# A change to a kernel

A Trainium2 kernel in raw Bass. Each change is traced through the code before it is run; then its result is given, and at the end why.

## The inputs

From the reference program:

~~~python
D_MODEL = 1024
BATCH = 1
SEQ = 256
DEPTH = 2
N_MIXERS = 2
N_RG_LAYERS = (DEPTH + 1) // 2
N_AT_LAYERS = DEPTH // 2
NORM_EPS = 1e-6
LRU_WIDTH = D_MODEL
LRU_N_BLOCKS = 4
LRU_BLOCK_W = LRU_WIDTH // LRU_N_BLOCKS
CONV_WIDTH = 4
LRU_C = 8.0
A_MIN, A_MAX = 0.9, 0.999
ATT_WIDTH = D_MODEL
N_HEADS = 8
HEAD_DIM = ATT_WIDTH // N_HEADS
ROT_DIM = HEAD_DIM // 4
ROPE_THETA = 500000.0
MOBA_BLOCK = 256
MOBA_TOPK = 3
Q_CHUNK = 16
kernel_name = "hybrid_rglru_moba_gated"
_drawn_inputs = setup_inputs
def setup_inputs(seed: int = 0) -> dict:
    key = jax.random.key(seed)
    ks = jax.random.split(key, 20)
    na, nb = N_RG_LAYERS, N_AT_LAYERS
    f32 = jnp.float32
    def nrm(k, shape, fan_in):
        return jax.random.normal(k, shape, f32) * (fan_in ** -0.5)
    a_c = jax.random.uniform(ks[9], (na, LRU_WIDTH), f32, A_MIN, A_MAX)
    a0 = a_c ** (1.0 / LRU_C)
    lam = jnp.log(a0) - jnp.log1p(-a0)
    return {
        "x": jax.random.normal(ks[0], (BATCH, SEQ, D_MODEL), f32),
        "rg_norm": 1.0 + 0.02 * jax.random.normal(ks[1], (na, D_MODEL), f32),
        "rg_w_in": nrm(ks[2], (na, D_MODEL, 2 * LRU_WIDTH), D_MODEL),
        "rg_conv_w": nrm(ks[3], (na, CONV_WIDTH, LRU_WIDTH), CONV_WIDTH),
        "rg_conv_b": 0.01 * jax.random.normal(ks[4], (na, LRU_WIDTH), f32),
        "rg_w_rgate": nrm(ks[5], (na, LRU_N_BLOCKS, LRU_BLOCK_W, LRU_BLOCK_W), LRU_BLOCK_W),
        "rg_b_rgate": 0.01 * jax.random.normal(ks[6], (na, LRU_N_BLOCKS, LRU_BLOCK_W), f32),
        "rg_w_igate": nrm(ks[7], (na, LRU_N_BLOCKS, LRU_BLOCK_W, LRU_BLOCK_W), LRU_BLOCK_W),
        "rg_b_igate": 0.01 * jax.random.normal(ks[8], (na, LRU_N_BLOCKS, LRU_BLOCK_W), f32),
        "rg_lambda": lam,
        "rg_w_out": nrm(ks[10], (na, LRU_WIDTH, D_MODEL), LRU_WIDTH),
        "at_norm": 1.0 + 0.02 * jax.random.normal(ks[11], (nb, D_MODEL), f32),
        "at_w_in": nrm(ks[12], (nb, D_MODEL, 4 * ATT_WIDTH), D_MODEL),
        "at_w_out": nrm(ks[13], (nb, ATT_WIDTH, D_MODEL), ATT_WIDTH),
        "final_norm": 1.0 + 0.02 * jax.random.normal(ks[14], (D_MODEL,), f32),
    }
def setup_inputs(seed=0):
    import zlib
    import numpy as np
    out = dict(_drawn_inputs(seed))
    spreads = {}
    factors = {'rg_norm': 6.063,
     'rg_b_rgate': 8.0,
     'rg_b_igate': 8.0,
     'at_norm': 8.0,
     'final_norm': 2.879}
    for name, (base, spread) in spreads.items():
        noise = np.random.default_rng([zlib.crc32(name.encode()), seed]).standard_normal(out[name].shape)
        drawn = base * np.exp(spread * noise) if base else spread * noise
        out[name] = __import__('jax').numpy.asarray(drawn.astype(out[name].dtype))
    for name, factor in factors.items():
        out[name] = (out[name] * factor).astype(out[name].dtype)
    return out
~~~

## The kernel

This version passes the check below. Parts that the changes do not touch are left out, as marked.

~~~python
from contextlib import ExitStack
import numpy as np
import concourse.bass as bass
from concourse import mybir
from concourse.alu_op_type import AluOpType as ALU
D = 1024
T = 256
P = 128
KT = D // P
WARM = 20
NPIECE = 4
TT = T // P
NR = 4
CW = D // NR
HT = CW // P
TAPS = 4
ROT = 32
HALF = ROT // 2
EPS = 1e-6
SCALE = float(P) ** -0.5
NTERM = 8
NCONST = TAPS + 4
CHUNK = KT * CW
GCHUNK = HT * 2 * CW
S_XQ, S_GK, S_RV, S_OG, S_O2 = range(5)
NSLOT = 5
F32, F32R, BF16 = mybir.dt.float32, mybir.dt.float32r, mybir.dt.bfloat16
ACT = mybir.ActivationFunctionType
AX = mybir.AxisListType.X
def build(nc, x_t, w_xq, w_gk, w_ri, w_v, w_og, w_o2, consts, tables, out_t):
    ctx = ExitStack()
    with ctx:
        def sb(name, cols, dt=F32):
            return ctx.enter_context(nc.sbuf_tensor(name, [P, cols], dt))
        def sem(name):
            return ctx.enter_context(nc.semaphore(name))
        raw = [sb(f"raw{j}", CHUNK) for j in range(NSLOT)]
        whi = [sb(f"whi{j}", CHUNK, F32R) for j in range(NSLOT)]
        wlo = [sb(f"wlo{j}", CHUNK, F32R) for j in range(NSLOT)]
        xt = sb("xt", KT * T)
        hhi, hlo = sb("hhi", KT * T, F32R), sb("hlo", KT * T, F32R)
        sq = sb("sq", KT * T)
        cg = sb("cg", (NCONST + 3) * KT)
        tab = sb("tab", 2 * P + 2 * TT * HALF)
        ones = sb("ones", P)
        ssum = sb("ssum", T)
        ssum2 = sb("ssum2", T)
        xn, gs = sb("xn", HT * T), sb("gs", HT * T)
        zeros = sb("zeros", 2 * T, BF16)
        warm = sb("warm", 1)
# ... lines 51 to 61 left out
        tr, ti, tg = sb("tr", HT * T), sb("ti", HT * T), sb("tg", HT * T)
        av, a2 = sb("av", HT * T), sb("a2", HT * T)
        mv, ix = sb("mv", HT * T), sb("ix", HT * T)
        uu, hh = sb("uu", HT * T), sb("hh", HT * T)
        sg, yy = sb("sg", HT * T), sb("yy", HT * T)
        yhi, ylo = sb("yhi", HT * T, F32R), sb("ylo", HT * T, F32R)
        qk = sb("qk", TT * 4 * P)
        rt, vv = mv, ix
        qT, kT = tr, ti
        pr = sb("pr", HT * 3 * P)
        pT = sb("pT", HT * 3 * P)
        mx, nb, rs, rc = (sb(n, HT * TT) for n in ("mx", "nb", "rs", "rc"))
        def psum(name):
            return ctx.enter_context(nc.psum_tensor(name, [P, 2 * T], F32))
        W = [psum(f"work{i}") for i in range(4)]
        A = [psum(f"acc{i}") for i in range(4)]
        def v3(t, n, m, at=0):
            return t[:, at:at + n * m].rearrange("p (n m) -> p n m", n=n)
        def f(t):
            return t.bitcast(F32)
        con, gn = cg[:, 0:NCONST * KT], cg[:, NCONST * KT:]
        idm, rp = tab[:, 0:2 * P], tab[:, 2 * P:]
        g_rg, g_at, g_fin = (gn[:, i * KT:(i + 1) * KT] for i in range(3))
        cos_t, sin_t = (rp[:, i * TT * HALF:(i + 1) * TT * HALF] for i in range(2))
        ident, mask = idm[:, 0:P], idm[:, P:2 * P]
        sums_before = (0, KT // 2 - 1, KT // 2 - 1 + KT - 1, KT - 2 + KT - 1)
        raw_in = [sem(f"raw_in{j}") for j in range(NSLOT)]
        x_in = [sem(f"x_in{c}") for c in range(NPIECE)]
        w0_in = [sem(f"w0_in{c}") for c in range(2)]
        hi_rdy = [sem(f"hi_rdy{j}") for j in range(NSLOT)]
        lo_rdy = [sem(f"lo_rdy{j}") for j in range(NSLOT)]
        used = [sem(f"used{j}") for j in range(NSLOT)]
        (c_in, i_in, half_hi, half_lo, diag_rdy, rb_done, rb_rdy, const_rdy, sq_rdy, ss_done, std_rdy, h_hi, h_lo, c4_rdy, ssum_step, gn_rdy, xn_rdy, lam_abs, lam_step, hb_rdy, e_lam,
         zero_done, con_v_rdy, cb_v_rdy, i_done, out_done, xc_init, conv_step, xchi_rdy,
         xclo_rdy, tr_rdy, ti_rdy, tg_rdy, a_rdy, a2_rdy, a2c_rdy, m_rdy, ix_rdy, u_rdy, scan_rdy, sg_rdy, y_rdy,
         yhi_rdy, ylo_rdy, x1_rdy, rtok_rdy, q_rdy, k_rdy, v_rdy, rope_m, rope_rdy, t_done,
         qT_rdy, kT_rdy, s_done, masked, mx_rdy, nb_rdy, exp_rdy, rc_rdy, pr_rdy, pT_done, pT_a,
         pT_v, o_done, out_w, out_rdy, xg_rdy, ssum2_step, pool_out, pool_waited, tg1_rdy) = (sem(n) for n in (
             "c_in i_in half_hi half_lo diag_rdy rb_done rb_rdy const_rdy sq_rdy ss_done std_rdy h_hi h_lo c4_rdy ssum_step gn_rdy xn_rdy lam_abs lam_step hb_rdy e_lam "
             "zero_done con_v_rdy cb_v_rdy i_done out_done xc_init conv_step xchi_rdy "
             "xclo_rdy tr_rdy ti_rdy tg_rdy a_rdy a2_rdy a2c_rdy m_rdy ix_rdy u_rdy scan_rdy sg_rdy y_rdy "
             "yhi_rdy ylo_rdy x1_rdy rtok_rdy q_rdy k_rdy v_rdy rope_m rope_rdy t_done "
             "qT_rdy kT_rdy s_done masked mx_rdy nb_rdy exp_rdy rc_rdy pr_rdy pT_done pT_a "
             "pT_v o_done out_w out_rdy xg_rdy ssum2_step pool_out pool_waited tg1_rdy").split())
        block = ctx.enter_context(nc.Block())
        @block.sync
        def _(sp):
            def load(j, n, dram, at, words=CHUNK, first=False):
                if not first:
                    sp.wait_ge(hi_rdy[j], n)
                    sp.wait_ge(lo_rdy[j], n)
                sp.dma_start(raw[j][:, 0:words],
                             dram[bass.ds(at, 1), :, :].rearrange("a p c -> p (a c)")).then_inc(raw_in[j], 16)
            for c in range(NPIECE):
                w = slice(c * KT * T // NPIECE, (c + 1) * KT * T // NPIECE)
# ... lines 117 to 121 left out
            load(S_RV, 0, w_ri, 0, GCHUNK, first=True)
            sp.dma_start(tab[:, :], tables).then_inc(i_in, 16)
            load(S_XQ, 1, w_xq, 1)
            load(S_GK, 1, w_gk, 1)
# ... lines 126 to 153 left out
        @block.gpsimd
        def _(pool):
            pool.memset(zeros[:, :], 0.0).then_inc(const_rdy, 1)
            pool.memset(ones[:, :], 1.0).then_inc(const_rdy, 1)
            pool.memset(eps[:, :], EPS).then_inc(const_rdy, 1)
            pool.memset(minus1[:, :], -1.0).then_inc(const_rdy, 1)
            ts, tt = pool.tensor_scalar, pool.tensor_tensor
            pool.wait_ge(c_in, 16)
            L8 = NR * HT
            con3 = v3(con, L8, NCONST)
            lam_in = con3[:, :, NCONST - 1]
            L = [lam[:, i * L8:(i + 1) * L8] for i in range(6)]
            steps = 0
            def chain(ins):
                nonlocal steps
                steps += 1
                ins.then_inc(lam_step, 1)
                pool.wait_ge(lam_step, steps)
            ts(v3(half_b, L8, 2), con3[:, :, TAPS + 1:TAPS + 3], 0.5, None, ALU.mult).then_inc(hb_rdy, 1)
            chain(ts(L[5], lam_in, 0.0, None, ALU.min))
            chain(ts(L[2], lam_in, 0.0, None, ALU.max))
            tt(L[0], L[5], L[2], ALU.subtract).then_inc(lam_abs, 1)
            def log_sigmoid():
                pool.wait_ge(e_lam, 1)
                e = L[1]
                chain(ts(L[2], e, 2.0, None, ALU.add))
# ... lines 180 to 189 left out
                c43 = v3(c4, L8, 2)
                ts(c43[:, :, 0], L[4], 4.0, None, ALU.mult).then_inc(c4_rdy, 1)
                ts(c43[:, :, 1], L[4], 8.0, None, ALU.mult).then_inc(c4_rdy, 1)
            log_sigmoid()
            def sum_tiles(n, tiles=KT):
                for k in range(1, tiles):
                    pool.wait_ge(sq_rdy, n * NPIECE + k // 2 + 1)
                    if k == 1 and n:
                        pool.wait_ge(ss_done, n)
                    if k > 1:
                        pool.wait_ge(ssum_step, sums_before[n] + k - 1)
                    a = sq[:, 0:T] if k == 1 else ssum[:, :]
                    tt(ssum[:, :], a, sq[:, k * T:(k + 1) * T], ALU.add).then_inc(ssum_step, 1)
            def waited():
                pool.sem_inc(pool_waited, 1)
            def conv_start(r):
                pool.wait_ge(con_v_rdy, r + 1)
                pool.wait_ge(xn_rdy, r + 1)
                waited()
                for m in range(HT):
                    c0 = m * NCONST
                    ts(xc[:, m * T:(m + 1) * T], xn[:, m * T:(m + 1) * T], con_v[:, c0 + TAPS - 1:c0 + TAPS],
                       con_v[:, c0 + TAPS:c0 + TAPS + 1], ALU.mult, ALU.add).then_inc(xc_init, 1)
            def split_lo(j, n, words=CHUNK):
                pool.wait_ge(hi_rdy[j], n + 1)
                tt(wlo[j][:, 0:words], raw[j][:, 0:words], f(whi[j])[:, 0:words], ALU.subtract).then_inc(lo_rdy[j], 1)
            def round1(r, first=False):
                pool.wait_ge(ix_rdy, r + 1)
                conv_start(r + 1)
                split_lo(S_RV, r + 1, GCHUNK)
                pool.wait_ge(tg_rdy, r + 1)
                waited()
                ts(tg[:, :], tg[:, :], 1.0, 1.0, ALU.mult, ALU.add).then_inc(tg1_rdy, 1)
                if not first:
                    pool.wait_ge(y_rdy, r)
                pool.wait_ge(tg1_rdy, r + 1)
                tt(sg[:, :], tg[:, :], gs[:, :], ALU.mult).then_inc(sg_rdy, 1)
# ... lines 227 to 237 left out
            sum_tiles(2, KT // 2)
            pool.wait_ge(xg_rdy, NPIECE)
            pool.wait_ge(rb_rdy, 3)
            s = slice((NPIECE - 1) * 2 * T, NPIECE * 2 * T)
            tt(v3(sq, 2, T, s.start), v3(xt, 2, T, s.start),
               rinv[:, :].rearrange("p (a t) -> p a t", a=1).to_broadcast([P, 2, T]), ALU.mult).then_inc(pool_out, 1)
        @block.tensor
        def _(pe):
            def mm(o, w, x, start=False, stop=False):
                return pe.matmul(o, w, x, start=start, stop=stop, skip_group_check=True)
            def split3(o, ahi, alo, bhi, blo, start, stop):
                mm(o, ahi, bhi, start=start)
                mm(o, ahi, blo)
                return mm(o, alo, bhi, stop=stop)
            def chunk_ready(j, n):
                pe.wait_ge(hi_rdy[j], n + 1)
                pe.wait_ge(lo_rdy[j], n + 1)
            def project(j, n, bank, wait_h=0, between={}, halves=None):
                if halves is None:
                    chunk_ready(j, n)
                for k in range(KT):
                    if k in between:
                        between[k]()
                    if halves is not None and k % (KT // 2) == 0:
                        pe.wait_ge(half_hi, halves + 2 * k // KT + 1)
                        pe.wait_ge(half_lo, halves + 2 * k // KT + 1)
                    if wait_h:
                        pe.wait_ge(h_hi, (wait_h - 1) * KT + k + 1)
                        pe.wait_ge(h_lo, (wait_h - 1) * KT + k + 1)
                    for m in range(HT):
                        w = slice(k * CW + m * P, k * CW + m * P + P)
                        h = slice(k * T, (k + 1) * T)
                        last = split3(bank[:, m * T:(m + 1) * T], whi[j][:, w], wlo[j][:, w], hhi[:, h], hlo[:, h],
                                      k == 0 and m == 0, k == KT - 1)
                last.then_inc(used[j], 1)
            def project_tok(j, n, bank, wait_h=0, between={}):
                chunk_ready(j, n)
                for k in range(KT):
                    if k in between:
                        between[k]()
                    if wait_h:
                        pe.wait_ge(h_hi, (wait_h - 1) * KT + k + 1)
                        pe.wait_ge(h_lo, (wait_h - 1) * KT + k + 1)
                    for t in range(TT):
                        w = slice(k * CW, (k + 1) * CW)
                        h = slice(k * T + t * P, k * T + t * P + P)
                        last = split3(bank[:, t * CW:(t + 1) * CW], hhi[:, h], hlo[:, h], whi[j][:, w], wlo[j][:, w],
                                      k == 0 and t == 0, k == KT - 1)
                last.then_inc(used[j], 1)
            def clear_acc():
                for a in A:
                    last = mm(a[:, :], zeros[:, 0:P], zeros[:, :], start=True)
                last.then_inc(zero_done, 1)
            def project_out(j, n, yn, last_of_layer=False, y_hi=yhi, y_lo=ylo, between={}):
                chunk_ready(j, n)
                pe.wait_ge(yhi_rdy, yn + 1)
                pe.wait_ge(ylo_rdy, yn + 1)
                for c in range(KT):
                    if c in between:
# ... lines 297 to 302 left out
                    if last_of_layer and c % 2 == 1 and c < KT - 1:
                        last.then_inc(out_done, 1)
                last.then_inc(used[j], 1)
            def sum_squares(n, bank, parts):
                pe.wait_ge(ssum_step, sums_before[n + 1])
                if len(parts) > 1:
                    pe.wait_ge(ssum2_step, KT // 2 - 1)
                for a in parts:
                    for t in range(TT):
                        last = mm(bank[:, t:t + 1], a[:, t * P:(t + 1) * P], ones[:, 0:1],
                                  start=a is ssum and t == 0, stop=a is parts[-1])
                last.then_inc(ss_done, 1)
            def sum_last_squares():
                for k in range(KT // 2, KT + 1):
                    if k == KT:
                        pe.wait_ge(ssum_step, sums_before[3])
                    elif k % 2 == 0:
                        pe.wait_ge(sq_rdy, 2 * NPIECE + k // 2 + 1)
                    for t in range(TT):
                        a, at = (sq, k * T) if k < KT else (ssum, 0)
                        last = mm(W[1][:, t:t + 1], a[:, at + t * P:at + (t + 1) * P], ones[:, 0:1],
                                  start=k == KT // 2 and t == 0, stop=k == KT)
                last.then_inc(ss_done, 1)
            def broadcast_rms(n, bank):
                pe.wait_ge(diag_rdy, n + 1)
                mm(bank[:, 0:T], ones[:, :], diag[:, :], start=True, stop=True).then_inc(rb_done, 1)
# ... lines 329 to 348 left out
            def next_branch(r):
                pe.wait_ge(xn_rdy, r)
                project(S_XQ, r, W[0])
            def this_gate(r):
                pe.wait_ge(gn_rdy, r)
                project(S_GK, r, W[1])
            project(S_XQ, 0, W[0], wait_h=1, halves=0)
            project(S_GK, 0, W[1], halves=2, between={5: lambda: sum_squares(0, W[3], (ssum, ssum2))})
            broadcast_rms(0, W[3])
# ... lines 358 to 370 left out
            def pv(r):
                pe.wait_ge(pT_a, r + 1)
                pe.wait_ge(pT_v, r + 1)
                for h in range(HT):
                    mm(W[1][:, h * T:(h + 1) * T], vv[:, h * P:(h + 1) * P], pT[:, h * 3 * P:h * 3 * P + T], start=True)
                    last = mm(W[1][:, h * T + P:(h + 1) * T], vv[:, CW + h * P:CW + (h + 1) * P],
                              pT[:, h * 3 * P + T:(h + 1) * 3 * P], stop=True)
                last.then_inc(o_done, 1)
            def scores(r):
                pe.wait_ge(qT_rdy, r + 1)
                pe.wait_ge(kT_rdy, r + 1)
                pe.wait_ge(v_rdy, r + 1)
                for h, b in ((0, 3), (1, 0)):
                    mm(W[b][:, 0:P], qT[:, h * T:h * T + P], kT[:, h * T:h * T + P], start=True, stop=True)
                    mm(W[b][:, P:3 * P], qT[:, h * T + P:(h + 1) * T], kT[:, h * T:(h + 1) * T],
                       start=True, stop=True).then_inc(s_done, 1)
            def key(r):
                pe.wait_ge(gn_rdy, r + NR)
                project_tok(S_GK, r + NR, W[2])
            def attend(r, first=False):
                n = r + NR
                if not first:
                    pe.wait_ge(pT_v, r)
                project_tok(S_RV, n, W[3])
                pe.wait_ge(rope_rdy, r + 1)
                if first:
                    pe.wait_ge(rb_rdy, 2)
                else:
                    pe.wait_ge(y_rdy, r + NR)
                for b, g0 in ((0, 0), (1, 2)):
                    for h in range(HT):
                        for t in range(TT):
                            last = pe.transpose(W[b][:, h * T + t * P:h * T + (t + 1) * P],
                                                qk[:, (t * 4 + g0 + h) * P:(t * 4 + g0 + h + 1) * P], ident)
                last.then_inc(t_done, 1)
                pe.wait_ge(k_rdy, r + 1)
                project(S_OG, n - 1, W[2], between={2: lambda: scores(r)})
                for h, b in ((0, 1), (1, 3)):
                    pe.wait_ge(pr_rdy, 4 * r + 2 * h + 2)
                    for i in range(3):
                        s = slice((h * 3 + i) * P, (h * 3 + i + 1) * P)
                        last = pe.transpose(W[b][:, i * P:(i + 1) * P], pr[:, s], ident)
                    last.then_inc(pT_done, 1)
            def next_query(r):
                pe.wait_ge(exp_rdy, 4 * r)
                project_tok(S_XQ, r + NR, W[0])
            pe.wait_ge(xn_rdy, NR)
            project_tok(S_XQ, NR, W[0], wait_h=2)
            pe.wait_ge(gn_rdy, NR)
            pe.wait_ge(tr_rdy, NR)
            project_tok(S_GK, NR, W[2], between={2: lambda: sum_squares(1, W[1], (ssum,)), 5: lambda: broadcast_rms(1, W[1])})
            clear_acc()
            pe.wait_ge(ti_rdy, NR)
            attend(0, first=True)
            next_query(1)
            pv(0)
            with pe.Fori(1, NR - 1) as r:
# ... lines 428 to 439 left out
        def _(act):
            def split_hi(j, n, words=CHUNK, slot_free=False):
                act.wait_ge(raw_in[j], 16 * n if j == S_XQ else 16 * n + 16)
                if not slot_free:
                    act.wait_ge(used[j], n)
                nc.scalar.activation(whi[j][:, 0:words], raw[j][:, 0:words], ACT.Copy).then_inc(hi_rdy[j], 1)
            act.dma_start(cg[:, :], consts).then_inc(c_in, 16)
            act.wait_ge(const_rdy, 3)
            nc.scalar.activation(warm[:, :], eps[:, :], ACT.Exp)
            L8 = NR * HT
            act.wait_ge(c_in, 16)
            def h_high(k, gain):
                nc.scalar.activation(hhi[:, k * T:(k + 1) * T], xt[:, k * T:(k + 1) * T], ACT.Copy,
                                     scale=gain[:, k:k + 1]).then_inc(h_hi, 1)
            def squares(c):
                s = slice(c * KT * T // NPIECE, (c + 1) * KT * T // NPIECE)
                nc.scalar.activation(sq[:, s], xt[:, s], ACT.Square).then_inc(sq_rdy, 1)
            def half_high(j, c):
                w = slice(c * CHUNK // 2, (c + 1) * CHUNK // 2)
                nc.scalar.activation(whi[j][:, w], raw[j][:, w], ACT.Copy).then_inc(half_hi, 1)
            def halves_high(j, before, between=None):
                half_high(j, 0)
                if between:
                    between()
                half_high(j, 1)
                act.wait_ge(half_hi, before + 2)
                act.sem_inc(hi_rdy[j], 1)
# ... lines 467 to 487 left out
            def rms(n, bank):
                act.wait_ge(ss_done, n + 1)
                nc.scalar.activation(rtok[:, 0:TT], bank[:, 0:TT], ACT.Sqrt, bias=eps[:, :], scale=1.0 / D)\
                    .then_inc(std_rdy, 1)
            def keep_rms(n, bank):
                act.wait_ge(rb_done, n + 1)
                nc.scalar.activation(rinv[:, :], bank[:, 0:T], ACT.Copy).then_inc(rb_rdy, 1)
# ... lines 495 to 499 left out
            def round1(r, first=False, last=False):
                def gate_tanh():
                    act.wait_ge(gn_rdy, r + 1)
                    if not first:
                        act.wait_ge(sg_rdy, r)
                    nc.scalar.activation(tg[:, :], gs[:, :], ACT.Tanh, scale=0.5).then_inc(tg_rdy, 1)
# ... lines 506 to 522 left out
                for i, (dst, rdy) in enumerate(((a2, a2_rdy), (av, a_rdy))):
                    for m in range(HT):
                        c = cb_v[:, HT * 2 + m * 2 + 1 - i:HT * 2 + m * 2 + 2 - i]
                        nc.scalar.activation(dst[:, m * T:(m + 1) * T], tr[:, m * T:(m + 1) * T], ACT.Exp,
                                             bias=c, scale=c).then_inc(rdy, 1)
                if not last:
                    gate_tanh()
# ... lines 530 to 532 left out
                if not first:
                    act.wait_ge(u_rdy, r)
                nc.scalar.activation(mv[:, :], a2[:, :], ACT.Sqrt, bias=1.0, scale=-1.0).then_inc(m_rdy, 1)
                if last:
                    gate_tanh()
# ... lines 538 to 546 left out
            round1(NR - 1, last=True)
            act.wait_ge(used[S_GK], NR)
            for c in range(NPIECE):
                act.wait_ge(x1_rdy, c + 1)
                h_high(2 * c, g_at)
                h_high(2 * c + 1, g_at)
                squares(c)
            rms(1, W[1])
            split_hi(S_RV, NR)
            act.wait_ge(rtok_rdy, 2)
            def token_scaled(dst, bank, rdy):
                for t in range(TT):
                    ins = nc.scalar.activation(dst(t), bank[:, t * CW:(t + 1) * CW], ACT.Copy,
                                               scale=rtok[:, TT + t:TT + t + 1])
                ins.then_inc(rdy, 1)
            def query(r):
                act.wait_ge(used[S_XQ], r + NR + 1)
                token_scaled(lambda t: qk[:, t * 4 * P:t * 4 * P + CW], W[0], q_rdy)
            def round2(r, first=False, last=False):
                n = r + NR
                split_hi(S_OG, n - 1)
                if first:
                    keep_rms(1, W[1])
                act.wait_ge(used[S_GK], n + 1)
                token_scaled(lambda t: qk[:, t * 4 * P + CW:(t + 1) * 4 * P], W[2], k_rdy)
                if not first:
                    split_hi(S_O2, r)
                act.wait_ge(used[S_RV], n + 1)
                if not first:
                    act.wait_ge(o_done, r)
                token_scaled(lambda t: vv[:, t * CW:(t + 1) * CW], W[3], v_rdy)
                act.wait_ge(t_done, r + 1)
                if not first:
                    act.wait_ge(s_done, 2 * r)
                nc.scalar.activation(qT[:, :], W[0][:, :], ACT.Copy).then_inc(qT_rdy, 1)
                split_hi(S_XQ, n + 1)
                for h, b in ((0, 3), (1, 0)):
                    act.wait_ge(nb_rdy, 2 * r + h + 1)
                    if not first:
                        act.wait_ge(pT_done, 2 * r)
                        act.wait_ge(rc_rdy, 2 * r)
                    for t in range(TT):
                        s = slice(0, P) if t == 0 else slice(P, 3 * P)
                        nc.scalar.activation(pr[:, h * 3 * P + s.start:h * 3 * P + s.stop], W[b][:, s], ACT.Exp,
                                             bias=nb[:, h * TT + t:h * TT + t + 1], scale=SCALE,
                                             accum_out=rs[:, h * TT + t:h * TT + t + 1]).then_inc(exp_rdy, 1)
                act.wait_ge(pT_done, 2 * r + 1)
                nc.scalar.activation(pT[:, 0:3 * P], W[1][:, 0:3 * P], ACT.Copy).then_inc(pT_a, 1)
                act.wait_ge(gn_rdy, n + 1)
                nc.scalar.activation(tg[:, :], gs[:, :], ACT.Tanh, scale=0.5).then_inc(tg_rdy, 1)
                if not last:
                    split_hi(S_GK, n + 1)
                    split_hi(S_RV, n + 1)
                    query(r + 1)
            query(0)
            round2(0, first=True)
            with act.Fori(1, NR - 1) as r:
                round2(r)
            round2(NR - 1, last=True)
            nc.scalar.activation(warm[:, :], eps[:, :], ACT.Sqrt)
            for c in range(NPIECE):
                act.wait_ge(x1_rdy, NPIECE + c + 1)
                squares(c)
            rms(2, W[1])
            keep_rms(2, W[1])
        @block.vector
        def _(dve):
            tt, stt, ts = nc.vector.tensor_tensor, nc.vector.scalar_tensor_tensor, nc.vector.tensor_scalar
            def split_lo(j, n, words=CHUNK):
                dve.wait_ge(hi_rdy[j], n + 1)
                tt(wlo[j][:, 0:words], raw[j][:, 0:words], f(whi[j])[:, 0:words], ALU.subtract)\
                    .then_inc(lo_rdy[j], 1)
            dve.wait_ge(c_in, 16)
            def h_low(k, gain, n):
                s = slice(k * T, (k + 1) * T)
                dve.wait_ge(h_hi, n * KT + k + 1)
                stt(hlo[:, s], xt[:, s], gain[:, k:k + 1], f(hhi)[:, s], ALU.mult, ALU.subtract).then_inc(h_lo, 1)
            def half_low(j, c, n):
                w = slice(c * CHUNK // 2, (c + 1) * CHUNK // 2)
                dve.wait_ge(half_hi, n)
                tt(wlo[j][:, w], raw[j][:, w], f(whi[j])[:, w], ALU.subtract).then_inc(half_lo, 1)
            def both_halves(j, n):
                dve.wait_ge(half_lo, n)
                dve.sem_inc(lo_rdy[j], 1)
# ... lines 631 to 638 left out
            def inverse_rms(n):
                dve.wait_ge(std_rdy, n + 1)
                if n:
                    dve.wait_ge(rb_done, n)
                nc.vector.reciprocal(rtok[:, TT:2 * TT], rtok[:, 0:TT]).then_inc(rtok_rdy, 1)
                dve.wait_ge(rtok_rdy, n + 1)
                for t in range(TT):
                    ins = ts(diag[:, t * P:(t + 1) * P], ident, rtok[:, TT + t:TT + t + 1], None, ALU.mult)
                ins.then_inc(diag_rdy, 1)
# ... lines 648 to 660 left out
            def normalise(dst, bank):
                return tt(v3(dst, HT, T), v3(bank, HT, T),
                          rinv[:, :].rearrange("p (a t) -> p a t", a=1).to_broadcast([P, HT, T]), ALU.mult)
            def branch(r, bank):
                nc.vector.tensor_copy(con_v[:, :], v3(con, NR, HT * NCONST)[:, bass.ds(r, 1), :]
                                      .rearrange("p a c -> p (a c)")).then_inc(con_v_rdy, 1)
                dve.wait_ge(used[S_XQ], r + 1)
                normalise(xn, bank).then_inc(xn_rdy, 1)
            def gate(r):
                dve.wait_ge(used[S_GK], r + 1)
                normalise(gs, W[1]).then_inc(gn_rdy, 1)
            def conv(r):
                dve.wait_ge(con_v_rdy, r + 1)
                dve.wait_ge(xn_rdy, r + 1)
                for i in range(1, TAPS):
                    for m in range(HT):
                        dve.wait_ge(xc_init, HT * r + m + 1)
                        if i > 1:
                            dve.wait_ge(conv_step, 6 * r + (i - 2) * HT + m + 1)
                        c = m * NCONST + TAPS - 1 - i
                        o = xc[:, m * T + i:(m + 1) * T]
                        stt(o, xn[:, m * T:(m + 1) * T - i], con_v[:, c:c + 1], o, ALU.mult, ALU.add)\
                            .then_inc(conv_step, 1)
            def y_split(n, other):
                y_hi, y_lo = (xchi, xclo) if other else (yhi, ylo)
                dve.wait_ge(y_rdy, n + 1)
                nc.vector.tensor_copy(y_hi[:, :], yy[:, :]).then_inc(yhi_rdy, 1)
                dve.wait_ge(yhi_rdy, n + 1)
                tt(y_lo[:, :], yy[:, :], f(y_hi)[:, :], ALU.subtract).then_inc(ylo_rdy, 1)
            def gate_constants(r):
                for src, at in ((half_b, 0), (c4, HT * 2)):
                    nc.vector.tensor_copy(cb_v[:, at:at + HT * 2], v3(src, NR, HT * 2)[:, bass.ds(r, 1), :]
                                          .rearrange("p a c -> p (a c)")).then_inc(cb_v_rdy, 1)
            def conv_split(r):
                dve.wait_ge(conv_step, 6 * r + 6)
                nc.vector.tensor_copy(xchi[:, :], xc[:, :]).then_inc(xchi_rdy, 1)
                dve.wait_ge(xchi_rdy, r + 1)
                tt(xclo[:, :], xc[:, :], f(xchi)[:, :], ALU.subtract).then_inc(xclo_rdy, 1)
# ... lines 699 to 706 left out
            def round1(r, first=False, last=False):
# ... lines 708 to 736 left out
                if last:
                    dve.wait_ge(tg_rdy, r + 1)
                    dve.wait_ge(gn_rdy, r + 1)
                    stt(sg[:, :], tg[:, :], 1.0, gs[:, :], ALU.add, ALU.mult).then_inc(sg_rdy, 1)
                dve.wait_ge(scan_rdy, HT * (r + 1))
                dve.wait_ge(sg_rdy, r + 1)
                stt(yy[:, :], hh[:, :], 0.5, sg[:, :], ALU.mult, ALU.mult).then_inc(y_rdy, 1)
                if not last:
                    gate_constants(r + 1)
                    split_lo(S_OG, r)
                if not first and not last:
                    dve.wait_ge(used[S_OG], r)
                y_split(r, last)
                if last:
# ... lines 751 to 755 left out
            def residual(c, n):
                if c < 3:
                    dve.wait_ge(out_done, 3 * n + c + 1)
                else:
                    dve.wait_ge(*((used[S_XQ], 2 * NR + 1) if n else (used[S_O2], 1)))
                s = slice(c * 2 * T, (c + 1) * 2 * T)
                tt(xt[:, s], A[c][:, :], xt[:, s], ALU.add).then_inc(x1_rdy, 1)
            for c in range(5):
                if c < 4:
                    residual(c, 0)
                if c > 0:
                    for k in (2 * c - 2, 2 * c - 1):
                        dve.wait_ge(x1_rdy, c)
                        h_low(k, g_at, 1)
            inverse_rms(1)
            def silu_out(r, first=False, last=False):
                dve.wait_ge(o_done, r + 1)
                dve.wait_ge(sg_rdy, NR + r + 1)
                stt(yy[:, :], W[1][:, :], 0.5, sg[:, :], ALU.mult, ALU.mult).then_inc(y_rdy, 1)
                if not first and not last:
                    dve.wait_ge(used[S_O2], r + 1)
                y_split(NR + r, last)
            qk4 = qk[:, :].rearrange("p (t g d) -> p t g d", t=TT, g=4)
            x1v, x2v = qk4[:, :, :, 0:HALF], qk4[:, :, :, HALF:ROT]
            rt5 = rt[:, :].rearrange("p (i t g d) -> p i t g d", i=4, t=TT, g=4)
            def table(t):
                return t.rearrange("p (t a d) -> p t a d", t=TT, a=1).to_broadcast([P, TT, 4, HALF])
            def round2(r, first=False, last=False):
                n = r + NR
                if first:
                    split_lo(S_RV, n)
                split_lo(S_OG, n - 1)
                dve.wait_ge(q_rdy, r + 1)
                dve.wait_ge(k_rdy, r + 1)
                for i, (a, b) in enumerate(((x1v, cos_t), (x2v, sin_t), (x2v, cos_t), (x1v, sin_t))):
                    tt(rt5[:, i, :, :, :], a, table(b), ALU.mult).then_inc(rope_m, 1)
                dve.wait_ge(rope_m, 4 * r + 4)
                tt(x1v, rt5[:, 0, :, :, :], rt5[:, 1, :, :, :], ALU.subtract)
                tt(x2v, rt5[:, 2, :, :, :], rt5[:, 3, :, :, :], ALU.add).then_inc(rope_rdy, 1)
                if not first:
                    split_lo(S_O2, r)
                dve.wait_ge(t_done, r + 1)
                nc.vector.tensor_copy(kT[:, :], W[1][:, :]).then_inc(kT_rdy, 1)
                for h, b in ((0, 3), (1, 0)):
                    dve.wait_ge(s_done, 2 * r + h + 1)
                    dia = W[b][:, :].rearrange("p (n m) -> p n m", n=2)[:, :, 0:P]
                    tt(dia, dia, mask.rearrange("p (a m) -> p a m", a=1).to_broadcast([P, 2, P]), ALU.add)\
                        .then_inc(masked, 1)
                    dve.wait_ge(masked, 2 * r + h + 1)
                    nc.vector.reduce_max(mx[:, h * TT:h * TT + 1], W[b][:, 0:P], AX).then_inc(mx_rdy, 1)
                    nc.vector.reduce_max(mx[:, h * TT + 1:h * TT + 2], W[b][:, P:3 * P], AX).then_inc(mx_rdy, 1)
                    dve.wait_ge(mx_rdy, 4 * r + 2 * h + 2)
                    ts(nb[:, h * TT:(h + 1) * TT], mx[:, h * TT:(h + 1) * TT], -SCALE, None, ALU.mult)\
                        .then_inc(nb_rdy, 1)
                for h in range(HT):
                    dve.wait_ge(exp_rdy, 4 * r + 2 * h + 2)
                    nc.vector.reciprocal(rc[:, h * TT:(h + 1) * TT], rs[:, h * TT:(h + 1) * TT]).then_inc(rc_rdy, 1)
                    dve.wait_ge(rc_rdy, 2 * r + h + 1)
                    for t in range(TT):
                        s = slice(h * 3 * P, h * 3 * P + P) if t == 0 else slice(h * 3 * P + P, (h + 1) * 3 * P)
                        ts(pr[:, s], pr[:, s], rc[:, h * TT + t:h * TT + t + 1], None, ALU.mult).then_inc(pr_rdy, 1)
                if first:
                    dve.wait_ge(rb_rdy, 2)
                dve.wait_ge(used[S_OG], n)
                normalise(gs, W[2]).then_inc(gn_rdy, 1)
                dve.wait_ge(pT_done, 2 * r + 2)
                nc.vector.tensor_copy(pT[:, 3 * P:6 * P], W[3][:, 0:3 * P]).then_inc(pT_v, 1)
                if not first:
                    split_lo(S_XQ, n + 1)
                dve.wait_ge(tg_rdy, NR + r + 1)
                dve.wait_ge(gn_rdy, n + 1)
                stt(sg[:, :], tg[:, :], 1.0, gs[:, :], ALU.add, ALU.mult).then_inc(sg_rdy, 1)
                if not last:
                    split_lo(S_GK, n + 1)
                    split_lo(S_RV, n + 1)
                silu_out(r, first, last)
# ... lines 832 to 842 left out
            inverse_rms(2)
            dve.wait_ge(rb_rdy, 3)
            for c in range(NPIECE - 1):
                dve.wait_ge(xg_rdy, c + 1)
                tt(v3(sq, 2, T, c * 2 * T), v3(xt, 2, T, c * 2 * T),
                   rinv[:, :].rearrange("p (a t) -> p a t", a=1).to_broadcast([P, 2, T]), ALU.mult).then_inc(out_rdy, 1)
def kernel(x, rg_norm, rg_w_in, rg_conv_w, rg_conv_b, rg_w_rgate, rg_b_rgate, rg_w_igate, rg_b_igate, rg_lambda,
           rg_w_out, at_norm, at_w_in, at_w_out, final_norm):
# ... lines 851 to 854 left out
    def chunks(w):
        n = w.shape[1] // CW
        return w.reshape(KT, P, n, CW).transpose(2, 1, 0, 3).reshape(n, P, CHUNK)
    def rows(w):
        return w.reshape(NR, HT, P, D).transpose(0, 2, 1, 3).reshape(NR, P, CHUNK)
    out1, out2 = rows(np.asarray(rg_w_out)[0]), rows(np.asarray(at_w_out)[0])
    w_in, w_at = chunks(np.asarray(rg_w_in)[0]), chunks(np.asarray(at_w_in)[0])
    ri = np.stack([np.asarray(rg_w_rgate)[0], np.asarray(rg_w_igate)[0]], 2)
    ri = ri.reshape(NR, HT, P, 2 * CW).transpose(0, 2, 1, 3).reshape(NR, P, GCHUNK)
    per_channel = np.stack([*np.asarray(rg_conv_w)[0], np.asarray(rg_conv_b)[0], np.asarray(rg_b_rgate)[0].reshape(D),
                            np.asarray(rg_b_igate)[0].reshape(D), np.asarray(rg_lambda)[0]])
    inv_freq = f32(500000.0) ** (-np.arange(0, ROT, 2, dtype=f32) / f32(ROT))
    ang = np.arange(T, dtype=f32)[:, None] * inv_freq[None, :]
    rope = np.stack([np.cos(ang), np.sin(ang)]).astype(f32).reshape(2, TT, P, HALF).transpose(2, 0, 1, 3)
    causal = np.where(np.tril(np.ones((P, P), bool)), f32(0), f32(-3e38)).astype(f32)
    arrays = {
        "x_t": np.asarray(x)[0].T.reshape(KT, P, T).transpose(1, 0, 2).reshape(P, KT * T),
        "w_xq": np.concatenate([w_in[:NR], w_at[:NR], out2[NR - 1:]]),
        "w_gk": np.concatenate([w_in[NR:], w_at[NR:2 * NR]]),
        "w_ri": ri,
        "w_v": w_at[2 * NR:3 * NR],
        "w_og": np.concatenate([out1[:NR - 1], w_at[3 * NR:]]),
        "w_o2": np.concatenate([out1[NR - 1:], out2[:NR - 1]]),
        "consts": np.concatenate([
            per_channel.reshape(NCONST, KT, P).transpose(2, 1, 0).reshape(P, KT * NCONST),
            np.stack([np.asarray(rg_norm)[0], np.asarray(at_norm)[0], np.asarray(final_norm)])
              .reshape(3, KT, P).transpose(2, 0, 1).reshape(P, 3 * KT)], 1),
        "tables": np.concatenate([np.eye(P, dtype=f32), causal, rope.reshape(P, 2 * TT * HALF)], 1),
    }
    arrays = {k: c(v) for k, v in arrays.items()}
    nc = bacc.Bacc("TRN2", target_bir_lowering=False, num_devices=1)
    ins = [nc.dram_tensor(k, v.shape, mybir.dt.from_np(v.dtype), kind="ExternalInput").ap() for k, v in arrays.items()]
    out = nc.dram_tensor("out_t", (P, KT * T), F32, kind="ExternalOutput").ap()
    build(nc, *ins, out)
# ... lines 889 to 892 left out
~~~

## The check

Each version is built for the chip and then run in the instruction-level simulator with its race detector on. The run must end, and the outputs must be finite and agree with the reference within bounds. A version can fail by a data race, a semaphore race, a deadlock, NaN or inf, wrong values, a read of memory that it has not written, or a refusal by the build. The simulator fills memory that was never written with NaN and refuses most reads of bytes that still belong to an earlier tile.

## Change 1, to the kernel above

~~~diff
--- before.py
+++ after.py
@@ -16,6 +16,7 @@
 TAPS = 4
 ROT = 32
 HALF = ROT // 2
+RTOP = 2 * ROT - HALF
 EPS = 1e-6
 SCALE = float(P) ** -0.5
 NTERM = 8
@@ -41,7 +42,7 @@
         hhi, hlo = sb("hhi", KT * T, F32R), sb("hlo", KT * T, F32R)
         sq = sb("sq", KT * T)
         cg = sb("cg", (NCONST + 3) * KT)
-        tab = sb("tab", 2 * P + 2 * TT * HALF)
+        tab = sb("tab", 2 * P + 2 * T)
         ones = sb("ones", P)
         ssum = sb("ssum", T)
         ssum2 = sb("ssum2", T)
@@ -65,8 +66,8 @@
         uu, hh = sb("uu", HT * T), sb("hh", HT * T)
         sg, yy = sb("sg", HT * T), sb("yy", HT * T)
         yhi, ylo = sb("yhi", HT * T, F32R), sb("ylo", HT * T, F32R)
-        qk = sb("qk", TT * 4 * P)
-        rt, vv = mv, ix
+        rot = sb("rot", HT * T)
+        vv = ix
         qT, kT = tr, ti
         pr = sb("pr", HT * 3 * P)
         pT = sb("pT", HT * 3 * P)
@@ -82,7 +83,7 @@
         con, gn = cg[:, 0:NCONST * KT], cg[:, NCONST * KT:]
         idm, rp = tab[:, 0:2 * P], tab[:, 2 * P:]
         g_rg, g_at, g_fin = (gn[:, i * KT:(i + 1) * KT] for i in range(3))
-        cos_t, sin_t = (rp[:, i * TT * HALF:(i + 1) * TT * HALF] for i in range(2))
+        cos_t, sin_t = (rp[:, i * T:(i + 1) * T] for i in range(2))
         ident, mask = idm[:, 0:P], idm[:, P:2 * P]
         sums_before = (0, KT // 2 - 1, KT // 2 - 1 + KT - 1, KT - 2 + KT - 1)
         raw_in = [sem(f"raw_in{j}") for j in range(NSLOT)]
@@ -94,13 +95,13 @@
         (c_in, i_in, half_hi, half_lo, diag_rdy, rb_done, rb_rdy, const_rdy, sq_rdy, ss_done, std_rdy, h_hi, h_lo, c4_rdy, ssum_step, gn_rdy, xn_rdy, lam_abs, lam_step, hb_rdy, e_lam,
          zero_done, con_v_rdy, cb_v_rdy, i_done, out_done, xc_init, conv_step, xchi_rdy,
          xclo_rdy, tr_rdy, ti_rdy, tg_rdy, a_rdy, a2_rdy, a2c_rdy, m_rdy, ix_rdy, u_rdy, scan_rdy, sg_rdy, y_rdy,
-         yhi_rdy, ylo_rdy, x1_rdy, rtok_rdy, q_rdy, k_rdy, v_rdy, rope_m, rope_rdy, t_done,
+         yhi_rdy, ylo_rdy, x1_rdy, rtok_rdy, q_rdy, k_rdy, v_rdy, rope_step,
          qT_rdy, kT_rdy, s_done, masked, mx_rdy, nb_rdy, exp_rdy, rc_rdy, pr_rdy, pT_done, pT_a,
          pT_v, o_done, out_w, out_rdy, xg_rdy, ssum2_step, pool_out, pool_waited, tg1_rdy) = (sem(n) for n in (
              "c_in i_in half_hi half_lo diag_rdy rb_done rb_rdy const_rdy sq_rdy ss_done std_rdy h_hi h_lo c4_rdy ssum_step gn_rdy xn_rdy lam_abs lam_step hb_rdy e_lam "
              "zero_done con_v_rdy cb_v_rdy i_done out_done xc_init conv_step xchi_rdy "
              "xclo_rdy tr_rdy ti_rdy tg_rdy a_rdy a2_rdy a2c_rdy m_rdy ix_rdy u_rdy scan_rdy sg_rdy y_rdy "
-             "yhi_rdy ylo_rdy x1_rdy rtok_rdy q_rdy k_rdy v_rdy rope_m rope_rdy t_done "
+             "yhi_rdy ylo_rdy x1_rdy rtok_rdy q_rdy k_rdy v_rdy rope_step "
              "qT_rdy kT_rdy s_done masked mx_rdy nb_rdy exp_rdy rc_rdy pr_rdy pT_done pT_a "
              "pT_v o_done out_w out_rdy xg_rdy ssum2_step pool_out pool_waited tg1_rdy").split())
         block = ctx.enter_context(nc.Block())
@@ -157,6 +158,7 @@
             pool.memset(ones[:, :], 1.0).then_inc(const_rdy, 1)
             pool.memset(eps[:, :], EPS).then_inc(const_rdy, 1)
             pool.memset(minus1[:, :], -1.0).then_inc(const_rdy, 1)
+            pool.memset(rot[:, :], 0.0).then_inc(const_rdy, 1)
             ts, tt = pool.tensor_scalar, pool.tensor_tensor
             pool.wait_ge(c_in, 16)
             L8 = NR * HT
@@ -270,14 +272,9 @@
                         last = split3(bank[:, m * T:(m + 1) * T], whi[j][:, w], wlo[j][:, w], hhi[:, h], hlo[:, h],
                                       k == 0 and m == 0, k == KT - 1)
                 last.then_inc(used[j], 1)
-            def project_tok(j, n, bank, wait_h=0, between={}):
+            def project_tok(j, n, bank):
                 chunk_ready(j, n)
                 for k in range(KT):
-                    if k in between:
-                        between[k]()
-                    if wait_h:
-                        pe.wait_ge(h_hi, (wait_h - 1) * KT + k + 1)
-                        pe.wait_ge(h_lo, (wait_h - 1) * KT + k + 1)
                     for t in range(TT):
                         w = slice(k * CW, (k + 1) * CW)
                         h = slice(k * T + t * P, k * T + t * P + P)
@@ -386,25 +383,18 @@
                        start=True, stop=True).then_inc(s_done, 1)
             def key(r):
                 pe.wait_ge(gn_rdy, r + NR)
-                project_tok(S_GK, r + NR, W[2])
+                project(S_GK, r + NR, W[2])
             def attend(r, first=False):
                 n = r + NR
                 if not first:
                     pe.wait_ge(pT_v, r)
                 project_tok(S_RV, n, W[3])
-                pe.wait_ge(rope_rdy, r + 1)
+                pe.wait_ge(k_rdy, r + 1)
+                project(S_OG, n - 1, W[2], between={2: lambda: scores(r)})
                 if first:
                     pe.wait_ge(rb_rdy, 2)
                 else:
                     pe.wait_ge(y_rdy, r + NR)
-                for b, g0 in ((0, 0), (1, 2)):
-                    for h in range(HT):
-                        for t in range(TT):
-                            last = pe.transpose(W[b][:, h * T + t * P:h * T + (t + 1) * P],
-                                                qk[:, (t * 4 + g0 + h) * P:(t * 4 + g0 + h + 1) * P], ident)
-                last.then_inc(t_done, 1)
-                pe.wait_ge(k_rdy, r + 1)
-                project(S_OG, n - 1, W[2], between={2: lambda: scores(r)})
                 for h, b in ((0, 1), (1, 3)):
                     pe.wait_ge(pr_rdy, 4 * r + 2 * h + 2)
                     for i in range(3):
@@ -413,12 +403,12 @@
                     last.then_inc(pT_done, 1)
             def next_query(r):
                 pe.wait_ge(exp_rdy, 4 * r)
-                project_tok(S_XQ, r + NR, W[0])
+                project(S_XQ, r + NR, W[0])
             pe.wait_ge(xn_rdy, NR)
-            project_tok(S_XQ, NR, W[0], wait_h=2)
+            project(S_XQ, NR, W[0], wait_h=2)
             pe.wait_ge(gn_rdy, NR)
             pe.wait_ge(tr_rdy, NR)
-            project_tok(S_GK, NR, W[2], between={2: lambda: sum_squares(1, W[1], (ssum,)), 5: lambda: broadcast_rms(1, W[1])})
+            project(S_GK, NR, W[2], between={2: lambda: sum_squares(1, W[1], (ssum,)), 5: lambda: broadcast_rms(1, W[1])})
             clear_acc()
             pe.wait_ge(ti_rdy, NR)
             attend(0, first=True)
@@ -559,26 +549,17 @@
                     ins = nc.scalar.activation(dst(t), bank[:, t * CW:(t + 1) * CW], ACT.Copy,
                                                scale=rtok[:, TT + t:TT + t + 1])
                 ins.then_inc(rdy, 1)
-            def query(r):
-                act.wait_ge(used[S_XQ], r + NR + 1)
-                token_scaled(lambda t: qk[:, t * 4 * P:t * 4 * P + CW], W[0], q_rdy)
             def round2(r, first=False, last=False):
                 n = r + NR
                 split_hi(S_OG, n - 1)
                 if first:
                     keep_rms(1, W[1])
-                act.wait_ge(used[S_GK], n + 1)
-                token_scaled(lambda t: qk[:, t * 4 * P + CW:(t + 1) * 4 * P], W[2], k_rdy)
                 if not first:
                     split_hi(S_O2, r)
                 act.wait_ge(used[S_RV], n + 1)
                 if not first:
                     act.wait_ge(o_done, r)
                 token_scaled(lambda t: vv[:, t * CW:(t + 1) * CW], W[3], v_rdy)
-                act.wait_ge(t_done, r + 1)
-                if not first:
-                    act.wait_ge(s_done, 2 * r)
-                nc.scalar.activation(qT[:, :], W[0][:, :], ACT.Copy).then_inc(qT_rdy, 1)
                 split_hi(S_XQ, n + 1)
                 for h, b in ((0, 3), (1, 0)):
                     act.wait_ge(nb_rdy, 2 * r + h + 1)
@@ -597,8 +578,6 @@
                 if not last:
                     split_hi(S_GK, n + 1)
                     split_hi(S_RV, n + 1)
-                    query(r + 1)
-            query(0)
             round2(0, first=True)
             with act.Fori(1, NR - 1) as r:
                 round2(r)
@@ -775,27 +754,32 @@
                 if not first and not last:
                     dve.wait_ge(used[S_O2], r + 1)
                 y_split(NR + r, last)
-            qk4 = qk[:, :].rearrange("p (t g d) -> p t g d", t=TT, g=4)
-            x1v, x2v = qk4[:, :, :, 0:HALF], qk4[:, :, :, HALF:ROT]
-            rt5 = rt[:, :].rearrange("p (i t g d) -> p i t g d", i=4, t=TT, g=4)
-            def table(t):
-                return t.rearrange("p (t a d) -> p t a d", t=TT, a=1).to_broadcast([P, TT, 4, HALF])
+            def on_heads(table, at, n):
+                return table[at:at + n, :].rearrange("p (a t) -> p a t", a=1).to_broadcast([n, HT, T])
+            def rotate(r, steps, slot, bank, dst, read, rdy):
+                dve.wait_ge(used[slot], r + NR + 1)
+                normalise(dst, bank).then_inc(read, 1)
+                dve.wait_ge(read, r + 1)
+                def part(x, at, n):
+                    return x[at:at + n, :].rearrange("p (a t) -> p a t", a=HT)
+                for src, to in ((0, ROT), (ROT, 0)):
+                    tt(part(rot, to, HALF), part(dst, src, HALF), on_heads(sin_t, src, HALF), ALU.mult)\
+                        .then_inc(rope_step, 1)
+                dve.wait_ge(rope_step, 6 * r + steps + 2)
+                tt(part(dst, 0, RTOP), part(dst, 0, RTOP), on_heads(cos_t, 0, RTOP), ALU.mult).then_inc(rope_step, 1)
+                dve.wait_ge(rope_step, 6 * r + steps + 3)
+                tt(dst[0:RTOP, :], dst[0:RTOP, :], rot[0:RTOP, :], ALU.add).then_inc(rdy, 1)
             def round2(r, first=False, last=False):
                 n = r + NR
                 if first:
                     split_lo(S_RV, n)
+                    dve.wait_ge(rb_rdy, 2)
+                    dve.wait_ge(const_rdy, 5)
+                rotate(r, 0, S_XQ, W[0], qT, q_rdy, qT_rdy)
                 split_lo(S_OG, n - 1)
-                dve.wait_ge(q_rdy, r + 1)
-                dve.wait_ge(k_rdy, r + 1)
-                for i, (a, b) in enumerate(((x1v, cos_t), (x2v, sin_t), (x2v, cos_t), (x1v, sin_t))):
-                    tt(rt5[:, i, :, :, :], a, table(b), ALU.mult).then_inc(rope_m, 1)
-                dve.wait_ge(rope_m, 4 * r + 4)
-                tt(x1v, rt5[:, 0, :, :, :], rt5[:, 1, :, :, :], ALU.subtract)
-                tt(x2v, rt5[:, 2, :, :, :], rt5[:, 3, :, :, :], ALU.add).then_inc(rope_rdy, 1)
+                rotate(r, 3, S_GK, W[2], kT, k_rdy, kT_rdy)
                 if not first:
                     split_lo(S_O2, r)
-                dve.wait_ge(t_done, r + 1)
-                nc.vector.tensor_copy(kT[:, :], W[1][:, :]).then_inc(kT_rdy, 1)
                 for h, b in ((0, 3), (1, 0)):
                     dve.wait_ge(s_done, 2 * r + h + 1)
                     dia = W[b][:, :].rearrange("p (n m) -> p n m", n=2)[:, :, 0:P]
@@ -814,8 +798,6 @@
                     for t in range(TT):
                         s = slice(h * 3 * P, h * 3 * P + P) if t == 0 else slice(h * 3 * P + P, (h + 1) * 3 * P)
                         ts(pr[:, s], pr[:, s], rc[:, h * TT + t:h * TT + t + 1], None, ALU.mult).then_inc(pr_rdy, 1)
-                if first:
-                    dve.wait_ge(rb_rdy, 2)
                 dve.wait_ge(used[S_OG], n)
                 normalise(gs, W[2]).then_inc(gn_rdy, 1)
                 dve.wait_ge(pT_done, 2 * r + 2)
@@ -859,14 +841,21 @@
         return w.reshape(NR, HT, P, D).transpose(0, 2, 1, 3).reshape(NR, P, CHUNK)
     out1, out2 = rows(np.asarray(rg_w_out)[0]), rows(np.asarray(at_w_out)[0])
     w_in, w_at = chunks(np.asarray(rg_w_in)[0]), chunks(np.asarray(at_w_in)[0])
+    qk_heads = (2 * NR, P, KT, HT, P)
     ri = np.stack([np.asarray(rg_w_rgate)[0], np.asarray(rg_w_igate)[0]], 2)
     ri = ri.reshape(NR, HT, P, 2 * CW).transpose(0, 2, 1, 3).reshape(NR, P, GCHUNK)
     per_channel = np.stack([*np.asarray(rg_conv_w)[0], np.asarray(rg_conv_b)[0], np.asarray(rg_b_rgate)[0].reshape(D),
                             np.asarray(rg_b_igate)[0].reshape(D), np.asarray(rg_lambda)[0]])
     inv_freq = f32(500000.0) ** (-np.arange(0, ROT, 2, dtype=f32) / f32(ROT))
     ang = np.arange(T, dtype=f32)[:, None] * inv_freq[None, :]
-    rope = np.stack([np.cos(ang), np.sin(ang)]).astype(f32).reshape(2, TT, P, HALF).transpose(2, 0, 1, 3)
+    cos, sin = np.cos(ang).astype(f32).T, np.sin(ang).astype(f32).T
+    rope = np.zeros((P, 2, T), f32)
+    rope[HALF:ROT, 0] = 1
+    for at, sign in ((0, 1), (ROT, -1)):
+        rope[at:at + HALF, 0], rope[at:at + HALF, 1] = cos, sign * sin
+    dims = np.r_[0:HALF, ROT:ROT + HALF, HALF:ROT, ROT + HALF:P]
     causal = np.where(np.tril(np.ones((P, P), bool)), f32(0), f32(-3e38)).astype(f32)
+    w_at[:2 * NR] = w_at[:2 * NR].reshape(qk_heads)[..., dims].reshape(2 * NR, P, CHUNK)
     arrays = {
         "x_t": np.asarray(x)[0].T.reshape(KT, P, T).transpose(1, 0, 2).reshape(P, KT * T),
         "w_xq": np.concatenate([w_in[:NR], w_at[:NR], out2[NR - 1:]]),
@@ -879,7 +868,7 @@
             per_channel.reshape(NCONST, KT, P).transpose(2, 1, 0).reshape(P, KT * NCONST),
             np.stack([np.asarray(rg_norm)[0], np.asarray(at_norm)[0], np.asarray(final_norm)])
               .reshape(3, KT, P).transpose(2, 0, 1).reshape(P, 3 * KT)], 1),
-        "tables": np.concatenate([np.eye(P, dtype=f32), causal, rope.reshape(P, 2 * TT * HALF)], 1),
+        "tables": np.concatenate([np.eye(P, dtype=f32), causal, rope.reshape(P, 2 * T)], 1),
     }
     arrays = {k: c(v) for k, v in arrays.items()}
     nc = bacc.Bacc("TRN2", target_bir_lowering=False, num_devices=1)
~~~

### Trace

1. Hunks in order.
- `RTOP` = 48.
- `tab` grows to 256 + 512 columns.
- `qk` and the alias `rt` go; new `rot` [128, 512].
- `cos_t`, `sin_t` become [128, 256].
- `rope_m`, `rope_rdy`, `t_done` are replaced by `rope_step`.
- Pool: fifth memset, of `rot`, on `const_rdy`.
- `project_tok` loses unused options.
- PE: q and k use `project` (W[0], W[2]); the q/k transposes go; the `rb_rdy`/`y_rdy` waits move behind `project(S_OG)`.
- ACT: `query`, the k copy and the qT copy go, with waits on `used[S_XQ]`, `used[S_GK]`, `t_done`, `s_done`.
- DVE: new `rotate` writes `qT`, `kT`, `rot`; `rb_rdy` wait moves up.
- Host: new rope table, q/k head columns permuted.

2. Values. `dims` places original 0:16 (x1) on partitions 0..15, original 32:48 on 16..31, original 16:32 (x2) on 32..47. The same permutation on q and k keeps the dot product. `project` gives `bank[:, m*T:(m+1)*T]` as head m, dims by tokens, the layout `scores` reads. (src 0, to 32): rot[32:48] = x1·sin. (src 32, to 0): rot[0:16] = x2·(−sin). After the cos multiply and add: x1cos − x2sin and x2cos + x1sin, matching the removed lines. Rows 16..31 get cos = 1 and rot = 0. `rinv` is per token along the free axis, as for `xn`. The arithmetic agrees.

3. Operand legality. Starts are partition 0 or 32. The Trainium skill, VectorE: DVE Perf Modes, says the back end refuses a `tensor_tensor` whose SBUF inputs start at different partitions, and such a pair can hang. Both inputs start at `src` in the sin products and at 0 otherwise; only the output moves, 16 partitions to another quadrant start. `normalise` has one PSUM input. Whether a 48-partition operand from 0 or a shifted output is refused, the Trainium skill does not say; that stays a build risk. SBUF: `tab` +448, `qk` −1024, `rot` +512 columns, a net shrink.

4. `rot` initialisation. The memset covers all of it; `dve.wait_ge(const_rdy, 5)` needs all five memsets. Existing waits such as `const_rdy, 3` still count the same first increments.

5. Deadlock? Round 0: DVE waits `rb_rdy, 2`; ACT's `keep_rms(1)` follows `split_hi(S_OG, 3)` and needs `rb_done` 2 from `broadcast_rms(1)` inside `project(S_GK, 4)`, which needs `diag_rdy` from `inverse_rms(1)`, earlier on DVE. `split_hi(S_OG, 3)` needs `used[S_OG]` 3 from layer 1. PE `k_rdy` 1 comes from the second `rotate`, after `split_lo(S_OG, 3)`, which `chunk_ready(S_OG, 3)` needs. `scores` waits `qT_rdy`, `kT_rdy` and `v_rdy`, the last after `used[S_RV]` 5. Round 1: `used[S_XQ]` 6 from `next_query(1)` needs `hi_rdy[S_XQ]` 6, from ACT `split_hi(S_XQ, 5)` in round 0, which carries its own `used[S_XQ], 5` wait; the low half for `first` lies in lines 227 to 237, left out, as is the PE loop body. No cycle shows.

6. `rope_step` counts. Six per round. r=0, q: wait 2, wait 3; k: wait 5, wait 6. r=3, k: 23, 24. One in-order engine increments, and each wait equals the total issued, so each is met by one set.

7. PSUM.
- W[0]: `next_query(r)` waits `exp_rdy` 4r; `scores` overwrites it after `qT_rdy`, which follows the `normalise` read through `q_rdy`.
- W[2]: `project(S_OG)` waits `k_rdy`.
- W[1]: the pr transposes wait `rb_rdy` 2 or `y_rdy`; `pv` follows `pT_a`.
- W[3]: `v_rdy` in `scores`, `pT_v` before `project_tok`. All closed.

8. `qT`, `kT` rewrites against PE reads: DVE waited `s_done` 2r − 1 and 2r in the previous round, so `scores(r−1)` is finished.

9. First write of `qT` = `tr` in round 0. ACT reads `tr` in `round1(NR-1)` (the Exp into `a2`, `av`, incrementing `a2_rdy`, `a_rdy`). The writer was ACT, behind `t_done`; it is now DVE. Is DVE ordered behind those reads? DVE waits `scan_rdy` 8 in the last `round1`, and the scan and `uu` consume `av` and `mv`; those waits sit in lines 708 to 736, left out, not guessed. Printed: the Exp instructions precede `h_high` and `keep_rms(1)` on ACT, and DVE waits `rb_rdy` 2. Whether that completion implies the earlier reads: ACT has a strict FIFO queue per the Trainium skill, PSUM — Partial Sum Buffer, and reads precede a later instruction's write. ACT's last tanh writes into `tr`, `ti` are consumed earlier in that chain. `kT` = `ti` was already written by DVE.

10. Same-engine hazards in `rotate`.
- `normalise` → sin products: `dve.wait_ge(read, r + 1)`.
- Sin products read `dst`, cos product rewrites it: `rope_step` +2.
- Cos product and `rot` → add: `rope_step` +3.
- The q add reads `rot[0:48]`; the k sin products rewrite rot[0:16] and rot[32:48]. No wait on `qT_rdy` is on DVE. Between them stand `split_lo(S_OG)`, the k `normalise`, and `dve.wait_ge(k_rdy, r + 1)`. That wait is on completion of a later instruction of the same queue. The VectorE page states that an op does not start until the previous one's pipe has emptied, and its warning concerns write visibility for read-after-write; this hazard is write-after-read. The add's reads have ended before `normalise` starts, and the rot writes issue only after `normalise` completes.
- The k add of round r against q sin products of round r+1: DVE waits `s_done`, which PE gives after `kT_rdy`; ordered by semaphores.
- `qT` rows 48..127 come from `normalise`, which was awaited before the add that increments `qT_rdy`.

11. Removed waits elsewhere. ACT's `pr` writes keep `pT_done` and `rc_rdy`. `split_hi(S_GK, n+1)` waits `used[S_GK]` n+1 itself. `normalise(gs, W[2])` in round 0 still follows `rb_rdy` 2, now earlier. `rinv` is next written by `keep_rms(2)` after `ss_done` 3, behind `x1_rdy` from DVE's later residuals. `vv` writes keep `used[S_RV]`, `o_done`. `tab` is read by DVE after `inverse_rms` used `ident` from the same DMA, and the DVE `i_in` wait is in left-out lines. `mv` has one user fewer.

12. Weighing. Values, counts and bank hand-overs hold. The riskiest new access is the k rewrite of `rot` after the q add reads it, closed by `dve.wait_ge(read, r + 1)` on the intervening `normalise`; a detector that demands a direct semaphore would report a race. Next comes a refusal of the partition-shifted output. Neither is certain, so the version is expected to pass.

Verdict before the run: it passes the check (chance of passing: 66 in 100).

### Result

The version passed the check.

## Why change 1 passed

A near version failed with a data race:

~~~text
RaceCondition: Single-core race (core 0)
WRITE(tr) without proper synchronization with prior op READ(tr) which is DVE instruction #133, but this WRITE is only synchronized with DVE instructions through #132.
Prior Instruction I-2453 : DVE TensorTensor wait:S[q_rdy]>=1 out=[dt.float32@rot_set+16384:[[512, 16], [1, 512]]] in=[dt.float32@tr_set:[[512, 16], [1, 512]], dt.float32@tab_set+512:[[768, 16], [0, 2], [1, 256]]] op=AluOpType.mult  update:S[rope_step]++1
Current Instruction I-2455 : DVE TensorTensor out=[dt.float32@tr_set:[[512, 48], [1, 512]]] in=[dt.float32@tr_set:[[512, 48], [1, 512]], dt.float32@tab_set+256:[[768, 48], [0, 2], [1, 256]]] op=AluOpType.mult  update:S[rope_step]++1
~~~

From that version to this one:

~~~diff
--- before.py
+++ after.py
@@ -766,4 +766,5 @@
                     tt(part(rot, to, HALF), part(dst, src, HALF), on_heads(sin_t, src, HALF), ALU.mult)\
                         .then_inc(rope_step, 1)
+                dve.wait_ge(rope_step, 6 * r + steps + 2)
                 tt(part(dst, 0, RTOP), part(dst, 0, RTOP), on_heads(cos_t, 0, RTOP), ALU.mult).then_inc(rope_step, 1)
                 dve.wait_ge(rope_step, 6 * r + steps + 3)
~~~

The rotary step stays on VectorE, but the change makes it an in-place sequence on `dst` (`qT` = `tr`, `kT` = `ti`), in the layout that `scores` reads. The tightest place is in `rotate`: two sin products read `dst[0:16]` and `dst[32:48]` into `rot`, then the cos product rewrites `dst[0:48]`. The line `dve.wait_ge(rope_step, 6 * r + steps + 2)` holds the rewrite until both products have completed: value 2 for q and 5 for k in round 0, 20 and 23 in round 3.

The near version lacks that line. Its message pairs I-2453, the first sin product (reads 16 partitions of `tr` after `q_rdy>=1`), with I-2455, the 48-partition cos product writing `tr` with no wait, synchronized only through #132 while the read is #133.

The deciding rule comes from the message: on VectorE a write after a read needs a wait or an explicit drain that covers the read; queue order does not count. The Trainium skill, VectorE: DVE Perf Modes, measures stale data only for read-after-write, and says that the next op starts after the pipe empties, except an op that is not held, which starts earlier. It reports no write-after-read damage, so the detector is stricter than that page; the effect on a chip is not run.

The trace in hindsight. Step 10 decided it, naming the `rope_step` +2 wait between the sin products and the cos product; step 6's counts (2, 3, 5, 6; 23, 24) recount. No step's conclusion is false, but step 9 puts the `scan_rdy` wait among the left-out lines, while `dve.wait_ge(scan_rdy, HT * (r + 1))` is printed.

Step 10's pipe-emptying argument omits the page's exception for ops not held, and the message shows queue order alone is refused. The `rot` rewrite is closed by the wait on the later `normalise`; the detector likely counts a completion as covering earlier DVE instructions ("through #132"). The pass settles, for build and simulator, step 3's shifted output and 48-partition operand, step 9's `tr` hand-over and step 12's doubt. Steps 5, 9 and 11 rested on left-out lines.

To carry over. When VectorE rewrites in place a tile that the instructions just before it read, check for a semaphore wait covering those reads, and run its value for the first and last round. The race detector does not take queue order alone as ordering such a write-after-read.
